# Reordering the last MLP group's seven-product steps and PSUM bank sets, and splitting the final two products across the row tails of both layers

A Trainium2 kernel in Tile, reviewed for correctness before it was run.

## The reference

~~~python
import jax, jax.numpy as jnp
from jax import lax
import numpy as np
D_MODEL = 1024
BATCH = 1
SEQ = 1024
DEPTH = 2
ROPE_THETA = 500000.0
NORM_EPS = 1e-6
Q_BLOCK = 128
D_FF = 4 * D_MODEL
N_EVEN = (DEPTH + 1) // 2
N_ODD = DEPTH // 2
A_HEADS = 8
A_HEAD_DIM = 64
A_WIDTH = A_HEADS * A_HEAD_DIM
A_ROT_DIM = A_HEAD_DIM // 4
IDX_HEADS = 16
IDX_DIM = 64
TOPK_MAX = 256
B_GROUPS = 8
B_GROUP_DIM = 64
B_WIDTH = B_GROUPS * B_GROUP_DIM
CONV_WIDTH = 3
EVEN_COLS = (A_WIDTH, A_WIDTH, A_WIDTH,
             IDX_HEADS * IDX_DIM, IDX_DIM, IDX_HEADS,
             B_WIDTH, B_WIDTH, B_WIDTH)
EVEN_IN_WIDTH = sum(EVEN_COLS)
EVEN_OUT_WIDTH = A_WIDTH + B_WIDTH
C_HEADS = 16
C_NOPE_DIM = 64
C_ROPE_DIM = 32
C_V_DIM = 64
C_Q_RANK = 384
C_KV_RANK = 256
kernel_name = 'hybrid_dsa_shortconv_mla_sandwich'
def _rms_norm(x, gain):
    xf = x.astype(jnp.float32)
    xf = xf * lax.rsqrt(jnp.mean(xf * xf, axis=-1, keepdims=True) + NORM_EPS)
    return xf.astype(x.dtype) * gain
def _rope_cos_sin(positions, rot_dim):
    inv_freq = ROPE_THETA ** (-jnp.arange(0, rot_dim, 2, dtype=jnp.float32) / rot_dim)
    ang = positions.astype(jnp.float32)[..., None] * inv_freq
    return jnp.cos(ang)[:, :, None, :], jnp.sin(ang)[:, :, None, :]
def _rotate(x, cos, sin):
    xf = x.astype(jnp.float32)
    x1, x2 = jnp.split(xf, 2, axis=-1)
    return jnp.concatenate([x1 * cos - x2 * sin, x2 * cos + x1 * sin], axis=-1).astype(x.dtype)
def _partial_rope(x, cos, sin):
    rot = 2 * cos.shape[-1]
    return jnp.concatenate([_rotate(x[..., :rot], cos, sin), x[..., rot:]], axis=-1)
def _to_blocks(a):
    b, s = a.shape[:2]
    return jnp.moveaxis(a.reshape(b, s // Q_BLOCK, Q_BLOCK, *a.shape[2:]), 1, 0)
def _from_blocks(o):
    nb, b, qb = o.shape[:3]
    return jnp.moveaxis(o, 0, 1).reshape(b, nb * qb, *o.shape[3:])
def _dsa_attention(q, k, v, q_idx, k_idx, w_idx):
    bsz, s, h, dh = q.shape
    n_blocks = s // Q_BLOCK
    top_k = min(TOPK_MAX, s // 4)
    key_pos = jnp.arange(s, dtype=jnp.int32)
    gather = jax.vmap(lambda kb, ib: kb[ib])
    def block(args):
        qb, qib, wib, start = args
        q_pos = start + jnp.arange(Q_BLOCK, dtype=jnp.int32)
        causal = key_pos[None, :] <= q_pos[:, None]
        rel = jax.nn.relu(jnp.einsum('bqhd,bsd->bqhs', qib, k_idx).astype(jnp.float32))
        score = jnp.einsum('bqhs,bqh->bqs', rel, wib)
        score = jnp.where(causal[None], score, -jnp.inf)
        _, sel = lax.top_k(score, top_k)
        valid = sel <= q_pos[None, :, None]
        k_sel = gather(k, sel)
        v_sel = gather(v, sel)
        logits = jnp.einsum('bqhd,bqkhd->bhqk', qb, k_sel).astype(jnp.float32) * (dh ** -0.5)
        logits = jnp.where(valid[:, None], logits, -jnp.inf)
        p = jax.nn.softmax(logits, axis=-1).astype(v.dtype)
        return jnp.einsum('bhqk,bqkhd->bqhd', p, v_sel).reshape(bsz, Q_BLOCK, h * dh)
    starts = jnp.arange(n_blocks, dtype=jnp.int32) * Q_BLOCK
    out = lax.map(block, (_to_blocks(q), _to_blocks(q_idx), _to_blocks(w_idx), starts))
    return _from_blocks(out)
def _short_conv(x_in, gate_b, gate_c, conv_w):
    u = gate_c * x_in
    y = lax.conv_general_dilated(u, conv_w[:, None, :].astype(u.dtype), window_strides=(1,),
                                 padding=[(CONV_WIDTH - 1, 0)],
                                 dimension_numbers=('NWC', 'WIO', 'NWC'),
                                 feature_group_count=u.shape[-1])
    return gate_b * y
def _sparse_attn_conv_mixer(h, rope_quarter, w_in, conv_w, w_out):
    cos, sin = rope_quarter
    bsz, s, _ = h.shape
    proj = h @ w_in
    offsets = np.cumsum(EVEN_COLS)[:-1].tolist()
    q, k, v, q_idx, k_idx, w_idx, gate_b, gate_c, x_in = jnp.split(proj, offsets, axis=-1)
    q = _partial_rope(q.reshape(bsz, s, A_HEADS, A_HEAD_DIM), cos, sin)
    k = _partial_rope(k.reshape(bsz, s, A_HEADS, A_HEAD_DIM), cos, sin)
    v = v.reshape(bsz, s, A_HEADS, A_HEAD_DIM)
    q_idx = _partial_rope(q_idx.reshape(bsz, s, IDX_HEADS, IDX_DIM), cos, sin)
    k_idx = _partial_rope(k_idx[:, :, None, :], cos, sin)[:, :, 0, :]
    w_idx = w_idx.astype(jnp.float32) * (IDX_HEADS ** -0.5 * IDX_DIM ** -0.5)
    attn = _dsa_attention(q, k, v, q_idx, k_idx, w_idx)
    conv = _short_conv(x_in, gate_b, gate_c, conv_w)
    return jnp.concatenate([attn, conv], axis=-1) @ w_out
def _mla_mixer(h, rope_mla, w_dq, q_norm, w_uq, w_dkv, kv_norm, w_ukv, w_o):
    cos, sin = rope_mla
    bsz, s, _ = h.shape
    q = (_rms_norm(h @ w_dq, q_norm) @ w_uq).reshape(bsz, s, C_HEADS, C_NOPE_DIM + C_ROPE_DIM)
    q_nope = q[..., :C_NOPE_DIM]
    q_rope = _rotate(q[..., C_NOPE_DIM:], cos, sin)
    kv_a = h @ w_dkv
    c_kv = _rms_norm(kv_a[..., :C_KV_RANK], kv_norm)
    k_rope = _rotate(kv_a[..., C_KV_RANK:][:, :, None, :], cos, sin)[:, :, 0, :]
    kv = (c_kv @ w_ukv).reshape(bsz, s, C_HEADS, C_NOPE_DIM + C_V_DIM)
    k_nope, v = kv[..., :C_NOPE_DIM], kv[..., C_NOPE_DIM:]
    scale = (C_NOPE_DIM + C_ROPE_DIM) ** -0.5
    key_pos = jnp.arange(s, dtype=jnp.int32)
    def block(args):
        qnb, qrb, start = args
        q_pos = start + jnp.arange(Q_BLOCK, dtype=jnp.int32)
        causal = key_pos[None, :] <= q_pos[:, None]
        logits = (jnp.einsum('bqhd,bshd->bhqs', qnb, k_nope)
                  + jnp.einsum('bqhr,bsr->bhqs', qrb, k_rope)).astype(jnp.float32) * scale
        logits = jnp.where(causal[None, None], logits, -jnp.inf)
        p = jax.nn.softmax(logits, axis=-1).astype(v.dtype)
        return jnp.einsum('bhqs,bshd->bqhd', p, v).reshape(bsz, Q_BLOCK, C_HEADS * C_V_DIM)
    starts = jnp.arange(s // Q_BLOCK, dtype=jnp.int32) * Q_BLOCK
    out = lax.map(block, (_to_blocks(q_nope), _to_blocks(q_rope), starts))
    return _from_blocks(out) @ w_o
def _squared_relu_mlp(h, w1, w2):
    return jnp.square(jax.nn.relu(h @ w1)) @ w2
def setup_inputs(seed: int = 0) -> dict:
    key = jax.random.key(seed)
    ks = jax.random.split(key, 20)
    def dense(k, shape, fan_in):
        return jax.random.normal(k, shape, jnp.float32) * (fan_in ** -0.5)
    def gain(k, shape):
        return 1.0 + 0.02 * jax.random.normal(k, shape, jnp.float32)
    return {
        'x': jax.random.normal(ks[0], (BATCH, SEQ, D_MODEL), jnp.float32),
        'positions': jnp.broadcast_to(jnp.arange(SEQ, dtype=jnp.int32), (BATCH, SEQ)),
        'norm_mix_pre': gain(ks[1], (DEPTH, D_MODEL)),
        'norm_mix_post': gain(ks[2], (DEPTH, D_MODEL)),
        'norm_ffn_pre': gain(ks[3], (DEPTH, D_MODEL)),
        'norm_ffn_post': gain(ks[4], (DEPTH, D_MODEL)),
        'even_w_in': dense(ks[5], (N_EVEN, D_MODEL, EVEN_IN_WIDTH), D_MODEL),
        'even_conv_w': dense(ks[6], (N_EVEN, CONV_WIDTH, B_WIDTH), CONV_WIDTH),
        'even_w_out': dense(ks[7], (N_EVEN, EVEN_OUT_WIDTH, D_MODEL), EVEN_OUT_WIDTH),
        'odd_w_dq': dense(ks[8], (N_ODD, D_MODEL, C_Q_RANK), D_MODEL),
        'odd_q_norm': gain(ks[9], (N_ODD, C_Q_RANK)),
        'odd_w_uq': dense(ks[10], (N_ODD, C_Q_RANK, C_HEADS * (C_NOPE_DIM + C_ROPE_DIM)), C_Q_RANK),
        'odd_w_dkv': dense(ks[11], (N_ODD, D_MODEL, C_KV_RANK + C_ROPE_DIM), D_MODEL),
        'odd_kv_norm': gain(ks[12], (N_ODD, C_KV_RANK)),
        'odd_w_ukv': dense(ks[13], (N_ODD, C_KV_RANK, C_HEADS * (C_NOPE_DIM + C_V_DIM)), C_KV_RANK),
        'odd_w_o': dense(ks[14], (N_ODD, C_HEADS * C_V_DIM, D_MODEL), C_HEADS * C_V_DIM),
        'mlp_w1': dense(ks[15], (DEPTH, D_MODEL, D_FF), D_MODEL),
        'mlp_w2': dense(ks[16], (DEPTH, D_FF, D_MODEL), D_FF),
    }
def reference(x, positions, norm_mix_pre, norm_mix_post, norm_ffn_pre, norm_ffn_post,
              even_w_in, even_conv_w, even_w_out,
              odd_w_dq, odd_q_norm, odd_w_uq, odd_w_dkv, odd_kv_norm, odd_w_ukv, odd_w_o,
              mlp_w1, mlp_w2):
    rope_quarter = _rope_cos_sin(positions, A_ROT_DIM)
    rope_mla = _rope_cos_sin(positions, C_ROPE_DIM)
    for layer in range(DEPTH):
        j = layer // 2
        hn = _rms_norm(x, norm_mix_pre[layer])
        if layer % 2 == 0:
            mix = _sparse_attn_conv_mixer(hn, rope_quarter, even_w_in[j], even_conv_w[j], even_w_out[j])
        else:
            mix = _mla_mixer(hn, rope_mla, odd_w_dq[j], odd_q_norm[j], odd_w_uq[j],
                             odd_w_dkv[j], odd_kv_norm[j], odd_w_ukv[j], odd_w_o[j])
        x = x + _rms_norm(mix, norm_mix_post[layer])
        hn = _rms_norm(x, norm_ffn_pre[layer])
        x = x + _rms_norm(_squared_relu_mlp(hn, mlp_w1[layer], mlp_w2[layer]), norm_ffn_post[layer])
    return x
_drawn_inputs = setup_inputs
def setup_inputs(seed=0):
    import zlib
    import numpy as np
    out = dict(_drawn_inputs(seed))
    spreads = {}
    factors = {'norm_mix_post': 3.107,
     'norm_ffn_pre': 3.604,
     'norm_ffn_post': 3.37,
     'odd_q_norm': 8.0,
     'odd_kv_norm': 5.176}
    for name, (base, spread) in spreads.items():
        noise = np.random.default_rng([zlib.crc32(name.encode()), seed]).standard_normal(out[name].shape)
        drawn = base * np.exp(spread * noise) if base else spread * noise
        out[name] = __import__('jax').numpy.asarray(drawn.astype(out[name].dtype))
    for name, factor in factors.items():
        out[name] = (out[name] * factor).astype(out[name].dtype)
    return out
~~~

## The kernel before

This version passed the check below.

Parts that the change does not touch are left out, as marked.

~~~python
import math
from collections import deque
from contextlib import ExitStack
import numpy as np
import concourse.bass as bass
import concourse.tile as tile
from concourse import bass_utils, mybir
from concourse._compat import with_exitstack
from concourse.masks import make_identity
F32 = mybir.dt.float32
F32R = mybir.dt.float32r
BF16 = mybir.dt.bfloat16
I32 = mybir.dt.int32
AF = mybir.ActivationFunctionType
ALU = mybir.AluOpType
AX = mybir.AxisListType
PSUM = bass.MemoryType.PSUM
P = 128
S = 1024
D = 1024
NB = S // P
EPS = 1e-6
THETA = 500000.0
BIG = 1e30
LOW = -3.4e38
TOPK = 256
PAGES, SPARE = 25, 2
LAG, MARGIN, EARLY = 2, 10, 15
class Mem:
    PAGE, PART = 8192, 2048
# ... lines 31 to 37 left out
    def __call__(self, shape, dtype, name="t"):
# ... lines 39 to 52 left out
        if self.empty and (best is None or (len(self.empty) > SPARE and self.empty[0][0] < best[0])):
            t0, tag = self.empty.popleft()
            self.low = min(self.low, len(self.empty))
            tile_ = self.pool.tile([P, self.PAGE // size], dtype, name=f"{name}_{self.clock}", tag=tag)
# ... lines 57 to 110 left out
def hybrid_kernel(ctx: ExitStack, tc: tile.TileContext, x, pos, g_mix_pre, g_mix_post, g_ffn_pre, g_ffn_post,
# ... lines 112 to 114 left out
    const = ctx.enter_context(tc.tile_pool(name="const", bufs=1))
    pages = ctx.enter_context(tc.tile_pool(name="pages", bufs=1))
    small = ctx.enter_context(tc.tile_pool(name="small", bufs=8))
    ps = ctx.enter_context(tc.tile_pool(name="ps", bufs=1, space=PSUM))
# ... lines 119 to 127 left out
    def psS(dtype=F32):
        count[0] += 1
        return ps.tile([P, 1024], dtype, name=f"psS_{count[0]}", tag="S", bufs=2)
    def psM(dtype=F32):
        count[0] += 1
        return ps.tile([P, 512], dtype, name=f"psM_{count[0]}", tag="M", bufs=3)
    def psO():
        count[0] += 1
        return ps.tile([P, 512], F32, name=f"psO_{count[0]}", tag="O", bufs=1)
    def sm(cols=1, dtype=F32, name="sm", bufs=8):
        count[0] += 1
        return small.tile([P, cols], dtype, name=f"{name}_{count[0]}", tag=f"{name}{cols}", bufs=bufs)
    idf = const.tile([P, P], F32, name="idf")
    make_identity(nc, idf)
    idr = const.tile([P, P], F32R, name="idr")
    nc.vector.tensor_copy(idr, idf)
    idb = const.tile([P, P], BF16, name="idb")
    nc.vector.tensor_copy(idb, idf)
    eps = const.tile([P, 1], F32, name="eps")
    nc.vector.memset(eps, EPS)
    tri = const.tile([P, P], BF16, name="tri")
# ... lines 149 to 151 left out
    pos_i = const.tile([P, NB], I32, name="pos_i")
    cw = const.tile([P, 12], F32, name="cw")
    nc.scalar.activation(const.tile([P, 1], F32, name="warm"), eps, AF.Sqrt)
    def bcast(vec, name, eng=None):
        n = vec.shape[-1]
        t = mem([P, n], F32, name)
        (eng or nc.gpsimd).dma_start(t, bass.AP(tensor=vec.tensor, offset=vec.offset, ap=[[0, P], [1, n]]))
        return t
    NF = 24
    tabs = const.tile([P, NB, 2, 2 * NF], F32, name="tabs")
    def rope_tables():
# ... lines 163 to 200 left out
        free(ang, k)
    def rope(eng, v, tb, off, n):
        shape = list(v.shape)
        t = mem([P, 2] + shape[1:], F32, "rope")
# ... lines 205 to 227 left out
    class Stream:
# ... lines 229 to 231 left out
        def load(self, upto):
            for j in range(len(self.raw) + self.done, min(upto, len(self.jobs))):
# ... lines 234 to 236 left out
                self.raw[j] = t
        def step(self, n=1):
            for _ in range(n):
                if self.done >= len(self.jobs):
# ... lines 241 to 251 left out
    def rstd(src, n, junk):
# ... lines 253 to 257 left out
        return r
    def prenorm(xt, gain):
        xn = mem([P, D], F32, "xn")
        r = rstd(xt, D, xn)
        nc.vector.scalar_tensor_tensor(xn, xt, r, gain, op0=ALU.mult, op1=ALU.mult)
        return xn
    def load_res(x_in, tb):
        xt = mem([P, D], F32, "xt")
        nc.sync.dma_start(xt, x_in[tb * P:(tb + 1) * P, :])
        return xt
    def residual(src, tb, gain, xt, x_out, eng=None, queue=None):
        t = mem([P, D], F32, "tt")
        r = rstd(src, D, t)
# ... lines 271 to 295 left out
    class Blocks:
        def __init__(self):
            self.t = {}
        def put(self, tb, xn, last=False):
            th, c = divmod(tb, 4)
            big = psS() if last else None
# ... lines 302 to 422 left out
    wsc = const.tile([P, NB, 16], F32, name="wsc")
# ... lines 424 to 452 left out
    def chunks(nk):
        if nk == 640:
            return [(0, 320, 0), (320, 320, 512)]
        return [(n0, max(min(512, nk - n0), 256), n0) for n0 in range(0, nk, 512)]
    def banks(s_, nk):
        return s_.rearrange("p (a b) -> p a b", b=512)[:, :, :320] if nk == 640 else s_[:, :nk]
    def like(v, nk):
        return v.rearrange("p (a b) -> p a b", b=320) if nk == 640 else v
    def score_item(c, qb, h):
        def go():
# ... lines 463 to 470 left out
            w = wsc[:, qb, c * 4 + h:c * 4 + h + 1]
            def add():
                if c == 0 and h == 0:
                    nc.vector.tensor_scalar(score[qb], r, w, None, op0=ALU.mult)
# ... lines 475 to 521 left out
    def gate_tile(fi, part):
# ... lines 523 to 526 left out
        def mms(th):
            w = gboxes[n]["w"]
            for kt in range(8):
                mm3(keep["s"][:, th * 512:(th + 1) * 512], w[:, 0, kt], w[:, 1, kt], hn.half(0, kt, th),
                    hn.half(1, kt, th), kt == 0, kt == 7)
        def last():
            s_ = keep["s"]
            free(gboxes[n]["w"])
# ... lines 535 to 572 left out
    NQ = NB - 2
    cand = const.tile([P, NQ], I32, name="cand")
    cnt = const.tile([P, NQ], F32, name="cnt")
    nmi = const.tile([P, NQ], I32, name="nmi")
    need = const.tile([P, NQ], F32, name="need")
# ... lines 578 to 594 left out
    def topk_items():
# ... lines 596 to 630 left out
        for j in range(NQ):
# ... lines 632 to 645 left out
            items.append((ties, 0.6 + 0.72 * (j + 3)))
        def end():
            free(*score_pages)
        items.append((end, 0.0))
# ... lines 650 to 678 left out
    class OutProj:
# ... lines 680 to 691 left out
        def begin(self):
# ... lines 693 to 695 left out
            self.lhs(0)
        def product(self, tb):
            s_ = self.s[tb] = psS()
            if tb + 1 < NB:
# ... lines 700 to 714 left out
        def rest(self, tb):
# ... lines 716 to 723 left out
            free(xt)
        def put(self, last=False):
            if self.lag:
                b, xn = self.lag.pop()
# ... lines 728 to 736 left out
    def unit_items(g, make):
# ... lines 738 to 780 left out
        def b_item(kb):
# ... lines 782 to 798 left out
            return go
        def end():
            while u["lag"]:
                av(*u["lag"].pop(0))
# ... lines 803 to 826 left out
    def spread(items, lo, hi):
        total = sum(w for _, w in items)
        res, at = [], 0.0
        for go, w in items:
            res.append((lo + (hi - lo) * (at + 0.5 * w) / total, go))
            at += w
        return res
    ptz = []
    cat = [[mem([P, 4, 512], F32, "cat")] for _ in range(2)]
    pr = {}
    def prep_pair(p):
        items = []
        st = pr[p] = {}
        def alloc_():
            st["q"] = mem([P, 2, S], F32R, "qs")
            st["k"] = mem([P, 2, S], F32R, "ks")
            st["l"] = mem([P, 2, S], F32R, "kl")
        items.append((alloc_, 0.1))
        def vsplit():
            st["v"] = mem([P, NB, 2, 2, 64], F32R, "vs")
            v = tok[4 + p // 2][:, :, (p % 2) * P:(p % 2 + 1) * P].rearrange("p a (h d) -> p a h d", d=64)
            split_lo(v, st["v"][:, :, :, 0], st["v"][:, :, :, 1])
        for hh in range(2):
            cs = slice((p % 2) * P + hh * 64, (p % 2) * P + hh * 64 + 64)
            def qsp(cs=cs, hh=hh):
                t = st["sp"] = mem([P, NB, P], F32R, "qsp")
                split_lo(
                    tok[p // 2][:, :, cs], t[:, :, hh * 64:hh * 64 + 64], t[:, :, 64 - hh * 64:128 - hh * 64])
            def ksp_(cs=cs, hh=hh):
                t = st["sp"] = mem([P, NB, P], F32R, "ksp")
                l = st["spl"] = mem([P, NB, P], F32R, "ksl")
                split_lo(tok[2 + p // 2][:, :, cs], t[:, :, 0:64], l[:, :, 0:64])
                for x_ in (t, l):
                    nc.gpsimd.tensor_scalar(x_[:, :, 64:128], f(x_[:, :, 0:64]), 1.0, 1.0, op0=ALU.mult, op1=ALU.mult)
            def tr(key, half, src, hh=hh):
                def go():
                    m = psM(F32R)
                    for i in range(4):
                        nc.tensor.transpose(m[:, i * P:(i + 1) * P], st[src][:, half * 4 + i], idr)
                    dst = st[key][:, hh, half * 512:(half + 1) * 512]
                    if half:
                        nc.vector.tensor_copy(dst, f(m))
                    else:
                        nc.scalar.activation(dst, f(m), AF.Copy)
                    if half:
                        free(st[src])
                return go
            items += [(qsp, 0.2), (tr("q", 0, "sp"), 0.3), (tr("q", 1, "sp"), 0.3), (ksp_, 0.2),
# ... lines 875 to 882 left out
    def unit_a(p, hh, g):
        def make():
            st = pr[p]
            def qk(dst, qb, n0, nn):
                nc.tensor.matmul(dst, st["q"][:, hh, qb * P:(qb + 1) * P], st["k"][:, hh, n0:n0 + nn],
                                 start=True, stop=False)
                nc.tensor.matmul(dst, st["q"][:, hh, qb * P:(qb + 1) * P], st["l"][:, hh, n0:n0 + nn],
                                 start=False, stop=True)
            return dict(mask=masks, qk=qk, v=lambda kb: st["v"][:, kb, hh],
                        dst=cat[g][p // 4][hh * 64:(hh + 1) * 64, p % 4, :])
        return make
    weave([(qkv_item(5, tb), 2.6) for tb in range(NB)], prep_pair(0))
    hn.free()
    GROUPS = 4
    class Mlp:
        UP, DOWN = (1, 2, 6, 5, 7, 3, 4), (1, 5, 6, 3, 7, 2, 4)
        def __init__(self, layer):
            self.layer = layer
            self.td = tc.dram_tile([7, P, 4096], F32, name=f"t_d{layer}")
            self.w1, self.w2, self.h, self.sums = {}, {}, {}, {}
            self.ready = {}
            self.tq = {}
            self.acc = [None] * 4
            self.steps = []
            for g in range(GROUPS):
                self.steps += [("up", g, n, i) for i, n in enumerate(self.UP)]
                self.steps += [("down", g, n, i) for i, n in enumerate(self.DOWN)]
            self.bank = {}
        def load(self, store, src, g, a, k):
            t = store[a, k] = mem([P, 2048], F32, "raw")
            nc.sync.dma_start(t, src[self.layer, g, a, k])
        def parts(self, v, lo_eng, keep=False):
            hi, lo = mem([P, 2048], F32R, "hi"), mem([P, 2048], F32R, "lo")
            for i, eng in enumerate(lo_eng):
                c = slice(i * 1024, (i + 1) * 1024)
                nc.scalar.activation(hi[:, c], v[:, c], AF.Copy)
                eng.tensor_tensor(lo[:, c], v[:, c], f(hi[:, c]), op=ALU.subtract)
            if not keep:
                free(v)
            return hi, lo
        def comb(self, out, a, b, op, eng=None):
            (eng or nc.vector).tensor_tensor(out, a, b, op=op)
            return out
        def flat(self, t):
            return t if len(t.shape) == 2 else t.rearrange("p a b -> p (a b)")
        def flatten(self, t):
            flat = self.flat(t)
            mem.of[id(flat)] = mem.of.pop(id(t))[:3] + (flat,)
            return flat
        def left(self, kind, g, n):
            if kind == "up":
                r, lo = self.w1, (nc.gpsimd, nc.gpsimd)
            else:
                r, lo = self.h, (nc.vector, nc.gpsimd)
            add, sub = ALU.add, ALU.subtract
            if kind == "up":
                if n == 1:
                    return self.parts(r[0, 0], lo, True)
                if n == 2:
                    res = self.parts(r[0, 1], lo, True)
                    self.comb(r[1, 0], r[0, 0], r[1, 0], sub)
                    return res
                if n == 6:
                    s2 = r["s2"] = mem([P, 2048], F32, "s2")
                    self.comb(s2, r[1, 1], r[1, 0], sub)
                    return self.parts(s2, lo, True)
                if n == 5:
                    self.comb(r[0, 0], r["s2"], r[0, 0], add)
                    res = self.parts(r.pop((0, 0)), lo)
                    self.comb(r[0, 1], r[0, 1], r["s2"], sub)
                    free(r.pop("s2"))
                    return res
                if n == 7:
                    return self.parts(r.pop((1, 0)), lo)
                if n == 3:
                    return self.parts(r.pop((0, 1)), lo)
                return self.parts(r.pop((1, 1)), lo)
            if n == 1:
                return self.parts(r[0, 0], lo, True)
            if n == 5:
                s = r["s"] = mem([P, 2048], F32, "s1")
                self.comb(s, r[1, 0], r[1, 1], add)
                return self.parts(s, lo, True)
            if n == 6:
                self.comb(r["s"], r["s"], r[0, 0], sub)
                return self.parts(r["s"], lo, True)
            if n == 3:
                self.comb(r["s"], r[0, 1], r["s"], sub)
                return self.parts(r.pop("s"), lo)
            if n == 7:
                self.comb(r[0, 0], r[0, 0], r[1, 0], sub)
                free(r.pop((1, 0)))
                return self.parts(r.pop((0, 0)), lo)
            if n == 2:
                return self.parts(r.pop((0, 1)), lo)
            return self.parts(r.pop((1, 1)), lo)
        def right(self, kind, g, n):
            add, sub = ALU.add, ALU.subtract
            if kind == "up" and g:
                return self.tq.pop((g, n))
            if kind == "up":
                lo = (nc.vector, nc.vector)
                r = self.x
                if n == 1:
                    res = self.parts(r[0, 0], lo, True)
                elif n == 2:
                    res = self.parts(r[1, 0], lo, True)
                elif n == 6:
                    t3 = r["t3"] = mem([P, 2048], F32, "t3")
                    t2 = r["t2"] = mem([P, 2048], F32, "t2")
                    self.comb(t3, r[1, 1], r[0, 1], sub)
                    self.comb(t2, t3, r[0, 0], add)
                    res = self.parts(t2, lo, True)
                elif n == 5:
                    self.comb(r[0, 1], r[0, 1], r[0, 0], sub)
                    free(r.pop((0, 0)))
                    res = self.parts(r.pop((0, 1)), lo)
                elif n == 7:
                    res = self.parts(r.pop("t3"), lo)
                elif n == 3:
                    res = self.parts(r.pop((1, 1)), lo)
                else:
                    self.comb(r["t2"], r[1, 0], r["t2"], sub)
                    free(r.pop((1, 0)))
                    res = self.parts(r.pop("t2"), lo)
                return res
            r, lo = self.w2, (nc.gpsimd, nc.gpsimd)
            if n == 1:
                return self.parts(r[0, 0], lo, True)
            if n == 5:
                self.comb(r[0, 0], r[0, 1], r[0, 0], sub)
                return self.parts(r[0, 0], lo, True)
            if n == 6:
                self.comb(r[0, 0], r[1, 1], r[0, 0], sub)
                return self.parts(r[0, 0], lo, True)
            if n == 3:
                res = self.parts(r[1, 1], lo, True)
                self.comb(r[0, 1], r[1, 1], r[0, 1], sub)
                free(r.pop((1, 1)))
                return res
            if n == 7:
                return self.parts(r.pop((0, 1)), lo)
            if n == 2:
                res = self.parts(r[1, 0], lo, True)
                self.comb(r[0, 0], r[1, 0], r[0, 0], sub)
                free(r.pop((1, 0)))
                return res
            return self.parts(r.pop((0, 0)), lo)
        def begin(self, x):
            self.x0 = x
            for a, k in ((0, 0), (0, 1)):
                self.load(self.w1, w1, 0, a, k)
        def begin_rest(self):
            for a, k in ((1, 0), (1, 1)):
                self.load(self.w1, w1, 0, a, k)
        def prep(self, s):
            if s >= len(self.steps) or s in self.ready:
                return
            kind, g, n, i = self.steps[s]
            if s == 0:
                self.x = {key: self.flatten(t) for key, t in self.x0.items()}
            self.ready[s] = self.left(kind, g, n), self.right(kind, g, n)
        def loads(self, s):
            kind, g, n, i = self.steps[s]
            if kind == "up" and g == 0 and GROUPS > 1:
                (hi, lo) = self.ready[s][1]
                nc.sync.dma_start(self.td[n - 1, :, 0:2048], f(hi))
                nc.sync.dma_start(self.td[n - 1, :, 2048:4096], f(lo))
            k2, g2, n2, i2 = self.steps[s + 2] if s + 2 < len(self.steps) else (None,) * 4
            if k2 == "up" and g2:
                t = mem([P, 2048], F32R, "th"), mem([P, 2048], F32R, "tl")
                for h in range(2):
                    nc.sync.dma_start(f(t[h]), self.td[n2 - 1, :, h * 2048:(h + 1) * 2048])
                self.tq[g2, n2] = t
            order = ((0, 0), (0, 1), (1, 1), (1, 0)) if kind == "up" else ((0, 0), (0, 1), (1, 0), (1, 1))
            if i >= 3:
                if kind == "up":
                    self.load(self.w2, w2, g, *order[i - 3])
                elif g + 1 < GROUPS:
                    self.load(self.w1, w1, g + 1, *order[i - 3])
        def product(self, s, js=range(4)):
            kind, g, n, i = self.steps[s]
            (sh, sl), (th, tl) = self.ready[s]
            new = n == 1 or n == (2 if kind == "up" else 5) or n == (5 if kind == "up" else 2)
            if new and js[0] == 0:
                if s % 2:
                    b = [psS(), psS()]
                    self.bank[1] = [b[j // 2][:, j % 2 * 512:(j % 2 + 1) * 512] for j in range(4)], b
                else:
                    self.bank[0] = [psM(), psM(), psM(), psO()], None
            bank = self.bank[s % 2][0]
            for j in js:
                for q in range(4):
                    if kind == "up":
                        a = slice((j * 4 + q) * P, (j * 4 + q + 1) * P)
                    else:
                        a = slice(q * 512 + j * P, q * 512 + (j + 1) * P)
                    b = slice(q * 512, (q + 1) * 512)
                    for m, (l, r) in enumerate(((sh, th), (sh, tl), (sl, th))):
                        nc.tensor.matmul(bank[j], l[:, a], r[:, b], start=new and q == 0 and m == 0,
                                         stop=q == 3 and m == 2, skip_group_check=True)
            if js[-1] == 3:
                free(sh, sl, th, tl)
                del self.ready[s]
        def evac(self, s, js=None):
            kind, g, n, i = self.steps[s]
            banks, pairs = self.bank[s % 2]
            units = [(slice(j, j + 1), banks[j].rearrange("p (a b) -> p a b", b=512)) for j in range(4)]
            if pairs and js is None:
                units = [(slice(2 * u, 2 * u + 2), pairs[u].rearrange("p (a b) -> p a b", b=512)) for u in range(2)]
            if js is not None:
                units = [units[j] for j in js]
            v = nc.vector
            if kind == "up":
                new = {1: (0, 0), 6: (0, 1), 5: (1, 1), 4: (1, 0)}.get(n)
                if new:
                    self.hc = getattr(self, "hc", {})
                    self.hc[new] = mem([P, 4, 512], F32, "h")
                key = new or {2: (0, 0), 3: (0, 1), 7: (1, 1)}[n]
                t = self.hc[key]
                for sl_, b in units:
                    d = t[:, sl_]
                    if n == 4:
                        nc.scalar.activation(d, b, AF.Relu)
                        v.scalar_tensor_tensor(d, b, 0.0, d, op0=ALU.max, op1=ALU.mult)
                    elif new:
                        nc.scalar.activation(d, b, AF.Copy)
                    else:
                        v.tensor_tensor(d, b, d, op=ALU.add)
                        v.scalar_tensor_tensor(d, d, 0.0, d, op0=ALU.max, op1=ALU.mult)
                if not new or n == 4:
                    self.h[key[1], key[0]] = self.flatten(t)
                return
            if g == 0 and n == 1:
                self.free_acc()
            m_, b_ = {1: (0, 0), 2: (0, 0), 6: (0, 1), 3: (0, 1), 5: (1, 1), 7: (1, 1), 4: (1, 0)}[n]
            for sl_, b in units:
                j0, cnt_ = sl_.start, sl_.stop - sl_.start
                at = self.acc[2 * m_ + j0 // 2][:, j0 % 2:j0 % 2 + cnt_, b_ * 512:(b_ + 1) * 512]
                if g == 0 and n in (1, 5, 6, 4):
                    nc.scalar.activation(at, b, AF.Copy)
                else:
                    v.tensor_tensor(at, b, at, op=ALU.add)
        def free_acc(self):
            for u in range(4):
                self.acc[u] = mem([P, 2, D], F32, "acc")
        def run(self, finish):
            last = len(self.steps) - 1
            for s in range(last):
                if s == 0:
                    self.prep(0)
                self.prep(s + 1)
                self.loads(s)
                self.product(s)
                if s == 0:
                    finish()
                self.evac(s)
        def row(self, tb):
            s = len(self.steps) - 1
            if tb < 4:
                self.product(s, [tb])
                self.evac(s, [tb])
            return self.acc[tb // 2][:, tb % 2]
    def mlp_weights(layer):
        return Mlp(layer)
    def free_cat(tb):
        if tb % 4 == 3:
            free(*cat[tb // 4])
    def lhs_a(tb):
        t = mem([P, 4, P], F32, "convt")
        nc.sync.dma_start(t, conv_d.rearrange("(f p) t -> p f t", p=P)[:, :, tb * P:(tb + 1) * P])
        yield cat[tb // 4][0][:, :, tb % 4 * P:(tb % 4 + 1) * P]
        yield t
        free(t)
    units, extra = [], []
    lead = 28.
    for p in range(4):
        at = 72.0 * p
        units += [(g, unit_a(p, hh, g)) for hh in range(2) for g in range(2)]
        if p < 3:
            extra += spread(prep_pair(p + 1), at - lead + 2, at + 72 - lead - MARGIN)
        extra.append((at + 72 - lead, lambda p=p: free(*(pr[p][key] for key in ("q", "k", "l")))))
        extra.append((at + 73, lambda p=p: free(pr[p]["v"])))
    wo = out_weights(w_out)
    extra += spread([(wo[1].step, 1.0)] * 8, 216 - lead + 20, 288 - 14 - 1)
    op = OutProj(wo, lhs_a, g_mix_post[0:1, :], g_ffn_pre[0:1, :], x, xs_d[0], free_cat, mlp_weights(0))
    extra += [(288 - 24, op.begin), (288 - 14, lambda: op.product(0))]
    extra.append((288.5 - lead, lambda: free(*mask_pages)))
    attention(units, extra, lead)
    op.rest(0)
    op.run(1)
    def mlp(op, tail):
        m = op.follow
        m.run(op.finish)
        tail(m.row, m.acc)
    qa = {}
    ck = {}
    krt = {}
    def tail0(down, acc):
        gp = bcast(g_ffn_post[0:1, :], "gp")
        gn = bcast(g_mix_pre[1:2, :], "gn")
        qn = bcast(q_norm, "qn")
        kn = bcast(kv_norm, "kn")
        wd = [[mem([P, 3, 672], F32R, "wd") for _ in range(3)] for _ in range(2)]
        def al(kt):
            return lambda: (wd[0][kt // 3][:, kt % 3], wd[1][kt // 3][:, kt % 3])
        st = Stream([("wd", w_d[kt * P:(kt + 1) * P, :], al(kt)) for kt in range(8)], ahead=2)
        st.step(2)
        kp = krt["pad"] = mem([P, 2, P], F32, "kpad")
        nc.vector.memset(kp, 0.0)
        xns, comp = {}, {}
        res, ls, sps = {}, {}, {}
        def s_down(tb):
            xts[tb] = load_res(xs_d[0], tb)
            sps[tb] = down(tb)
        def s_res(tb):
            res[tb] = residual(sps.pop(tb), tb, gp, xts.pop(tb), xs_d[1], nc.gpsimd)
            if tb % 2:
                free(acc[tb // 2])
        def s_pre(tb):
            xns[tb] = prenorm(res[tb], gn)
            free(res.pop(tb))
        def s_tr(tb):
            xn = xns.pop(tb)
            l = ls[tb] = mem([P, 2, 8, P], F32R, "lhs")
            for kh in range(2):
                m = psM()
                for i in range(4):
                    nc.tensor.transpose(m[:, i * P:(i + 1) * P], xn[:, (kh * 4 + i) * P:(kh * 4 + i + 1) * P], idf)
# ... lines 1212 to 1214 left out
        def s_mm(tb):
            l = ls.pop(tb)
            s_ = psS()
            for c0, n in ((0, 384), (384, 288)):
                o = 0 if c0 == 0 else 512
                for kt in range(8):
                    mm3(s_[:, o:o + n], l[:, 0, kt], l[:, 1, kt], wd[0][kt // 3][:, kt % 3, c0:c0 + n],
                        wd[1][kt // 3][:, kt % 3, c0:c0 + n], kt == 0, kt == 7)
            free(l)
            return s_
        def s_post(tb, s_):
# ... lines 1226 to 1230 left out
            nc.vector.tensor_copy(kr_[:, 0], s_[:, 768:800])
            rope(nc.gpsimd, kr_, tb, 16, 16)
            nc.vector.scalar_tensor_tensor(t[:, :384], s_[:, :384], rq, qn, op0=ALU.mult, op1=ALU.mult)
            nc.vector.scalar_tensor_tensor(t[:, 384:], s_[:, 512:768], rk, kn, op0=ALU.mult, op1=ALU.mult)
            nc.gpsimd.tensor_copy(k_[:, 0:32], kr_[:, 0])
            nc.gpsimd.tensor_copy(k_[:, 64:96], kr_[:, 0])
            free(kr_)
        def s_ct(tb):
# ... lines 1239 to 1244 left out
            t = comp.pop(tb)
            b = slice(tb % 4 * P, (tb % 4 + 1) * P)
            m = psM()
            for i in range(3):
                nc.tensor.transpose(m[:, i * P:(i + 1) * P], t[:, i * P:(i + 1) * P], idf)
            m2 = psM()
            for i in range(2):
                nc.tensor.transpose(m2[:, i * P:(i + 1) * P], t[:, (3 + i) * P:(4 + i) * P], idf)
# ... lines 1253 to 1259 left out
        for n in range(NB + 6):
            if 0 <= n - 2 < NB:
                s_pre(n - 2)
            if 0 <= n - 1 < NB:
                s_res(n - 1)
            if 0 <= n - 3 < NB:
                s_tr(n - 3)
            if 0 <= n - 5 < NB:
                s_ct(n - 5)
            s_ = s_mm(n - 4) if 0 <= n - 4 < NB else None
            if n < NB:
                s_down(n)
            if n == 0:
                st.step(6)
            if s_ is not None:
                s_post(n - 4, s_)
        free(gp, gn, qn, kn, kp)
        for a in wd:
            free(*a)
    mlp(op, tail0)
    uq, uv = {}, {}
    jobs = []
    def uq_alloc(c, i):
        def go():
            if i == 0:
                uq[c] = [mem([P, 3, 384], F32R, "uq") for _ in range(2)]
# ... lines 1286 to 1297 left out
    ws = Stream(jobs, ahead=3)
    ws.step(5)
    stage = [mem([P, 2, 224], F32, "qstage") for _ in range(8)]
    for t in stage:
        nc.gpsimd.memset(t, 0.0)
    for tb in range(NB):
        s_ = psS()
        for nh in range(2):
            ns = slice(nh * 512, (nh + 1) * 512)
            for kt in range(2):
                b = slice(tb % 4 * P, (tb % 4 + 1) * P)
                ct = ck[tb // 4][kt]
                mm3(s_[:, ns], ct[:, 0, b], ct[:, 1, b], uv[kt][:, 0, ns], uv[kt][:, 1, ns],
                    kt == 0, kt == 1)
        vt = mem([P, 1024], F32, "vt")
        nc.scalar.activation(vt, s_, AF.Copy)
        nc.gpsimd.dma_start(v_d[tb * P:(tb + 1) * P, :], vt)
        free(vt)
    free(uv[0], uv[1])
    def uq_item(c, tb):
        def go():
            m = psM()
            b = slice(tb % 4 * P, (tb % 4 + 1) * P)
            for kt in range(3):
                qt_ = qa[tb // 4][kt]
# ... lines 1323 to 1325 left out
            mv = m[:, :384].rearrange("p (a b) -> p a b", b=192)
            nc.scalar.activation(t[:, :, 0:128], mv[:, :, 0:128], AF.Copy, scale=96 ** -0.5)
            nc.scalar.activation(t[:, :, 160:224], mv[:, :, 128:192], AF.Copy, scale=96 ** -0.5)
            rope(nc.vector, t[:, :, 64:128].rearrange("p a (h d) -> p a h d", d=32), tb, 16, 16)
            nc.gpsimd.dma_start(q_d[tb * P:(tb + 1) * P, c * 448:(c + 1) * 448], t.rearrange("p a b -> p (a b)"))
            if tb in (1, 3, 5):
                ws.step(1)
            if tb == NB - 1:
                free(*uq[c])
# ... lines 1335 to 1355 left out
    def prep_c(p):
# ... lines 1357 to 1380 left out
        def qtr(hh, half):
            def go():
# ... lines 1383 to 1385 left out
                rows = 96 if hh == 0 else P
                cs = slice(0, 96) if hh == 0 else slice(96, 224)
                m = psM()
                for i in range(4):
                    nc.tensor.transpose(m[:rows, i * P:(i + 1) * P], q[:, half * 4 + i, cs], idf)
                b = slice(half * 512, (half + 1) * 512)
                split(m[:rows], qt[p, hh][:rows, 0, b], qt[p, hh][:rows, 1, b])
                if hh and half:
                    free(q)
            return go
# ... lines 1396 to 1398 left out
    def unit_c(p, hh, g):
        def make():
            st = pr[p]
            rows = 96 if hh == 0 else P
            if hh == 0 and p % 4 == 0:
                cat[g].append(mem([P, 4, 512], F32, "cat"))
            def qk(dst, qb, n0, nn):
# ... lines 1406 to 1408 left out
                diag = 0 <= d < nn
                nc.tensor.matmul(dst, qh, kh, start=True, stop=False)
                nc.tensor.matmul(dst, qh, kl, start=False, stop=False)
                nc.tensor.matmul(dst, ql, kh, start=False, stop=not diag)
                if diag:
                    nc.tensor.matmul(dst[:, d:d + P], idb, tri, start=False, stop=True)
            return dict(mask=None, qk=qk, v=lambda kb: st["v"][:, kb, hh],
                        dst=cat[g][p // 4][hh * 64:(hh + 1) * 64, p % 4, :])
        return make
# ... lines 1418 to 1426 left out
    for p in range(8):
# ... lines 1428 to 1431 left out
        if p < 6:
            extra.append((at + 72 - lead - EARLY, load_pair(p + 2)))
        extra.append((at + 36 - lead, lambda p=p: free(qt[p, 0])))
        extra.append((at + 72 - lead, lambda p=p: free(qt[p, 1])))
        extra.append((at + 73, lambda p=p: free(pr[p]["v"])))
    wo = out_weights(w_o)
    extra += spread([(wo[1].step, 1.0)] * 8, 504 - lead + 20, 576 - 14 - 1)
    op = OutProj(wo, lhs_c, g_mix_post[1:2, :], g_ffn_pre[1:2, :], xs_d[1], xs_d[2], free_cat, mlp_weights(1))
    extra += [(504.5 - lead, lambda: free(*kts[0], *ck[0], *ck[1])), (576.5 - lead, lambda: free(*kts[1]))]
    extra += [(576 - 24, op.begin), (576 - 14, lambda: op.product(0))]
    attention(units, extra, lead)
    op.rest(0)
    op.run(1)
    def tail1(down, acc):
        gp = bcast(g_ffn_post[1:2, :], "gp")
        for tb in range(NB - 1):
            xt = load_res(xs_d[2], tb)
            d = down(tb)
            if tb:
                free(residual(*last))
            last = (d, tb, gp, xt, out, nc.gpsimd)
        xt = load_res(xs_d[2], NB - 1)
        d = down(NB - 1)
        free(residual(*last[:5]))
        t = mem([P, D], F32, "tt")
        hs = [slice(0, 512), slice(512, 1024)]
        ss = sm(2, name="ssl")
        for i, h in enumerate(hs):
            nc.scalar.activation(t[:, h], d[:, h], AF.Square, accum_out=ss[:, i:i + 1])
        r = sm(1, name="rs")
        nc.vector.tensor_tensor(r, ss[:, 0:1], ss[:, 1:2], op=ALU.add)
        nc.scalar.activation(r, r, AF.Sqrt, bias=eps, scale=1.0 / D)
        nc.vector.reciprocal(r, r)
        for i, h in enumerate(hs):
            nc.vector.scalar_tensor_tensor(t[:, h], d[:, h], r, gp[:, h], op0=ALU.mult, op1=ALU.mult)
            nc.vector.tensor_tensor(xt[:, h], xt[:, h], t[:, h], op=ALU.add)
            (nc.sync, nc.scalar)[i].dma_start(out[(NB - 1) * P:, h], xt[:, h])
        free(xt, t, gp, *acc)
    mlp(op, tail1)
def _tiles(w, cols):
    k, n = w.shape
    return np.ascontiguousarray(w.reshape(k // P, P, n // cols, cols).transpose(2, 1, 0, 3).reshape(n // cols, P, -1))
def kernel(**inputs):
    import concourse.bacc as bacc
    a = {name: np.asarray(v) for name, v in inputs.items()}
    w_in = a["even_w_in"][0]
    uq = a["odd_w_uq"][0].reshape(384, 8, 2, 96)
    uq = np.concatenate([uq[:, :, 0, :], uq[:, :, 1, 64:], uq[:, :, 1, :64]], axis=2).reshape(384, 1536)
    ukv = a["odd_w_ukv"][0].reshape(256, 16, 2, 64)
    arrays = {
# ... lines 1482 to 1505 left out
    for name, v in arrays.items():
        v = np.ascontiguousarray(v)
        feeds[f"in_{name}"] = v
        args.append(nc.dram_tensor(f"in_{name}", v.shape, mybir.dt.from_np(v.dtype), kind="ExternalInput").ap())
    args.append(nc.dram_tensor("out_0_dram", (S, D), F32, kind="ExternalOutput").ap())
    with tile.TileContext(nc, schedule_with_timeline_sim=True) as tc:
        hybrid_kernel(tc, *args)
    r = bass_utils.run_bass_kernel_spmd(nc, [feeds], core_ids=[0])
    return r.results[0]["out_0_dram"].reshape(1, S, D)
~~~

## The change

The last of the four MLP groups gets its own product order, so that output rows 0–3 are finished two products before the end and the last two products (7 and 4) run under the tail's normalisation work. PSUM bank sets become an explicit string per step instead of step parity. The combining adds are cut in halves so that downstream work can start earlier. Layer 0's tail spreads its weight splitting over three trips, and layer 1's tail precomputes squares and gain products for rows 4–7 as soon as their right half is done.

~~~diff
--- before.py
+++ after.py
@@ -894,20 +894,24 @@
     weave([(qkv_item(5, tb), 2.6) for tb in range(NB)], prep_pair(0))
     hn.free()
     GROUPS = 4
     class Mlp:
-        UP, DOWN = (1, 2, 6, 5, 7, 3, 4), (1, 5, 6, 3, 7, 2, 4)
+        UP, DOWN = ((1, 2, 6, 5, 7, 3, 4), "ABABABA"), ((1, 5, 6, 3, 7, 2, 4), "BABABAB")
+        UP_LAST, DOWN_LAST = ((1, 2, 6, 5, 7, 4, 3), "ABABAAB"), ((2, 1, 5, 6, 3, 7, 4), "ABABABB")
         def __init__(self, layer):
             self.layer = layer
             self.td = tc.dram_tile([7, P, 4096], F32, name=f"t_d{layer}")
             self.w1, self.w2, self.h, self.sums = {}, {}, {}, {}
             self.ready = {}
             self.tq = {}
             self.acc = [None] * 4
-            self.steps = []
+            self.steps, self.sets = [], ""
             for g in range(GROUPS):
-                self.steps += [("up", g, n, i) for i, n in enumerate(self.UP)]
-                self.steps += [("down", g, n, i) for i, n in enumerate(self.DOWN)]
+                end = g == GROUPS - 1
+                for kind, (order, sets) in (("up", self.UP_LAST if end else self.UP),
+                                            ("down", self.DOWN_LAST if end else self.DOWN)):
+                    self.steps += [(kind, g, n, i) for i, n in enumerate(order)]
+                    self.sets += sets
             self.bank = {}
         def load(self, store, src, g, a, k):
             t = store[a, k] = mem([P, 2048], F32, "raw")
             nc.sync.dma_start(t, src[self.layer, g, a, k])
@@ -920,9 +924,10 @@
             if not keep:
                 free(v)
             return hi, lo
         def comb(self, out, a, b, op, eng=None):
-            (eng or nc.vector).tensor_tensor(out, a, b, op=op)
+            for c in (slice(0, 1024), slice(1024, 2048)):
+                (eng or nc.vector).tensor_tensor(out[:, c], a[:, c], b[:, c], op=op)
             return out
         def flat(self, t):
             return t if len(t.shape) == 2 else t.rearrange("p a b -> p (a b)")
         def flatten(self, t):
@@ -956,8 +961,9 @@
                     return self.parts(r.pop((1, 0)), lo)
                 if n == 3:
                     return self.parts(r.pop((0, 1)), lo)
                 return self.parts(r.pop((1, 1)), lo)
+            end = g == GROUPS - 1
             if n == 1:
                 return self.parts(r[0, 0], lo, True)
             if n == 5:
                 s = r["s"] = mem([P, 2048], F32, "s1")
@@ -967,15 +973,17 @@
                 self.comb(r["s"], r["s"], r[0, 0], sub)
                 return self.parts(r["s"], lo, True)
             if n == 3:
                 self.comb(r["s"], r[0, 1], r["s"], sub)
+                if end:
+                    free(r.pop((0, 1)))
                 return self.parts(r.pop("s"), lo)
             if n == 7:
                 self.comb(r[0, 0], r[0, 0], r[1, 0], sub)
                 free(r.pop((1, 0)))
                 return self.parts(r.pop((0, 0)), lo)
             if n == 2:
-                return self.parts(r.pop((0, 1)), lo)
+                return self.parts(r[0, 1] if end else r.pop((0, 1)), lo, end)
             return self.parts(r.pop((1, 1)), lo)
         def right(self, kind, g, n):
             add, sub = ALU.add, ALU.subtract
             if kind == "up" and g:
@@ -1021,13 +1029,16 @@
                 free(r.pop((1, 1)))
                 return res
             if n == 7:
                 return self.parts(r.pop((0, 1)), lo)
-            if n == 2:
-                res = self.parts(r[1, 0], lo, True)
+            if n == 2 and g == GROUPS - 1:
+                return self.parts(r[1, 0], lo, True)
+            if n == 2 or g == GROUPS - 1:
+                res = self.parts(r[1, 0], lo, True) if n == 2 else None
                 self.comb(r[0, 0], r[1, 0], r[0, 0], sub)
                 free(r.pop((1, 0)))
-                return res
+                if res:
+                    return res
             return self.parts(r.pop((0, 0)), lo)
         def begin(self, x):
             self.x0 = x
             for a, k in ((0, 0), (0, 1)):
@@ -1054,24 +1065,26 @@
                 for h in range(2):
                     nc.sync.dma_start(f(t[h]), self.td[n2 - 1, :, h * 2048:(h + 1) * 2048])
                 self.tq[g2, n2] = t
             order = ((0, 0), (0, 1), (1, 1), (1, 0)) if kind == "up" else ((0, 0), (0, 1), (1, 0), (1, 1))
+            if kind == "up" and g == GROUPS - 1:
+                order = ((1, 0), (0, 0), (0, 1), (1, 1))
             if i >= 3:
                 if kind == "up":
                     self.load(self.w2, w2, g, *order[i - 3])
                 elif g + 1 < GROUPS:
                     self.load(self.w1, w1, g + 1, *order[i - 3])
         def product(self, s, js=range(4)):
             kind, g, n, i = self.steps[s]
             (sh, sl), (th, tl) = self.ready[s]
-            new = n == 1 or n == (2 if kind == "up" else 5) or n == (5 if kind == "up" else 2)
+            new = n in (1, 2, 5)
             if new and js[0] == 0:
-                if s % 2:
+                if self.sets[s] == "B":
                     b = [psS(), psS()]
-                    self.bank[1] = [b[j // 2][:, j % 2 * 512:(j % 2 + 1) * 512] for j in range(4)], b
+                    self.bank["B"] = [b[j // 2][:, j % 2 * 512:(j % 2 + 1) * 512] for j in range(4)], b
                 else:
-                    self.bank[0] = [psM(), psM(), psM(), psO()], None
-            bank = self.bank[s % 2][0]
+                    self.bank["A"] = [psM(), psM(), psM(), psO()], None
+            bank = self.bank[self.sets[s]][0]
             for j in js:
                 for q in range(4):
                     if kind == "up":
                         a = slice((j * 4 + q) * P, (j * 4 + q + 1) * P)
@@ -1085,9 +1098,9 @@
                 free(sh, sl, th, tl)
                 del self.ready[s]
         def evac(self, s, js=None):
             kind, g, n, i = self.steps[s]
-            banks, pairs = self.bank[s % 2]
+            banks, pairs = self.bank[self.sets[s]]
             units = [(slice(j, j + 1), banks[j].rearrange("p (a b) -> p a b", b=512)) for j in range(4)]
             if pairs and js is None:
                 units = [(slice(2 * u, 2 * u + 2), pairs[u].rearrange("p (a b) -> p a b", b=512)) for u in range(2)]
             if js is not None:
@@ -1113,23 +1126,22 @@
                 if not new or n == 4:
                     self.h[key[1], key[0]] = self.flatten(t)
                 return
             if g == 0 and n == 1:
-                self.free_acc()
+                self.get_acc()
             m_, b_ = {1: (0, 0), 2: (0, 0), 6: (0, 1), 3: (0, 1), 5: (1, 1), 7: (1, 1), 4: (1, 0)}[n]
             for sl_, b in units:
                 j0, cnt_ = sl_.start, sl_.stop - sl_.start
                 at = self.acc[2 * m_ + j0 // 2][:, j0 % 2:j0 % 2 + cnt_, b_ * 512:(b_ + 1) * 512]
                 if g == 0 and n in (1, 5, 6, 4):
                     nc.scalar.activation(at, b, AF.Copy)
                 else:
                     v.tensor_tensor(at, b, at, op=ALU.add)
-        def free_acc(self):
+        def get_acc(self):
             for u in range(4):
                 self.acc[u] = mem([P, 2, D], F32, "acc")
         def run(self, finish):
-            last = len(self.steps) - 1
-            for s in range(last):
+            for s in range(len(self.steps) - 2):
                 if s == 0:
                     self.prep(0)
                 self.prep(s + 1)
                 self.loads(s)
@@ -1137,12 +1149,15 @@
                 if s == 0:
                     finish()
                 self.evac(s)
         def row(self, tb):
-            s = len(self.steps) - 1
+            s = len(self.steps) - 2 + tb // 2
+            if tb == 0:
+                self.prep(s + 1)
             if tb < 4:
-                self.product(s, [tb])
-                self.evac(s, [tb])
+                for j in (tb % 2 * 2, tb % 2 * 2 + 1):
+                    self.product(s, [j])
+                    self.evac(s, [j])
             return self.acc[tb // 2][:, tb % 2]
     def mlp_weights(layer):
         return Mlp(layer)
     def free_cat(tb):
@@ -1182,13 +1197,17 @@
         gp = bcast(g_ffn_post[0:1, :], "gp")
         gn = bcast(g_mix_pre[1:2, :], "gn")
         qn = bcast(q_norm, "qn")
         kn = bcast(kv_norm, "kn")
-        wd = [[mem([P, 3, 672], F32R, "wd") for _ in range(3)] for _ in range(2)]
+        wd = [[], []]
         def al(kt):
-            return lambda: (wd[0][kt // 3][:, kt % 3], wd[1][kt // 3][:, kt % 3])
+            def go():
+                if kt % 3 == 0:
+                    for w in wd:
+                        w.append(mem([P, 3, 672], F32R, "wd"))
+                return wd[0][kt // 3][:, kt % 3], wd[1][kt // 3][:, kt % 3]
+            return go
         st = Stream([("wd", w_d[kt * P:(kt + 1) * P, :], al(kt)) for kt in range(8)], ahead=2)
-        st.step(2)
         kp = krt["pad"] = mem([P, 2, P], F32, "kpad")
         nc.vector.memset(kp, 0.0)
         xns, comp = {}, {}
         res, ls, sps = {}, {}, {}
@@ -1268,10 +1287,10 @@
                 s_ct(n - 5)
             s_ = s_mm(n - 4) if 0 <= n - 4 < NB else None
             if n < NB:
                 s_down(n)
-            if n == 0:
-                st.step(6)
+            if 1 <= n <= 3:
+                st.step((2, 2, 4)[n - 1])
             if s_ is not None:
                 s_post(n - 4, s_)
         free(gp, gn, qn, kn, kp)
         for a in wd:
@@ -1443,31 +1462,43 @@
     op.rest(0)
     op.run(1)
     def tail1(down, acc):
         gp = bcast(g_ffn_post[1:2, :], "gp")
-        for tb in range(NB - 1):
-            xt = load_res(xs_d[2], tb)
+        xr = [load_res(xs_d[2], tb) for tb in range(NB)]
+        h0, h1 = slice(0, 512), slice(512, 1024)
+        ts, ss = {}, {}
+        def early(tb):
+            d = acc[tb // 2][:, tb % 2]
+            t = ts[tb] = mem([P, D], F32, "tt")
+            ss[tb] = sm(2, name="ssl")
+            nc.scalar.activation(t[:, h0], d[:, h1], AF.Square, accum_out=ss[tb][:, 1:2])
+            nc.gpsimd.tensor_tensor(t[:, h1], d[:, h1], gp[:, h1], op=ALU.mult)
+        def late(tb):
+            d = acc[tb // 2][:, tb % 2]
+            t, s_, xt = ts.pop(tb), ss.pop(tb), xr[tb]
+            j = mem([P, 512], F32, "jk")
+            nc.scalar.activation(j, d[:, h0], AF.Square, accum_out=s_[:, 0:1])
+            nc.vector.tensor_tensor(t[:, h0], d[:, h0], gp[:, h0], op=ALU.mult)
+            r = sm(1, name="rs")
+            nc.vector.tensor_tensor(r, s_[:, 0:1], s_[:, 1:2], op=ALU.add)
+            nc.scalar.activation(r, r, AF.Sqrt, bias=eps, scale=1.0 / D)
+            nc.vector.reciprocal(r, r)
+            for i, h in enumerate((h0, h1)):
+                nc.vector.scalar_tensor_tensor(xt[:, h], t[:, h], r, xt[:, h], op0=ALU.mult, op1=ALU.add)
+                (nc.sync, nc.scalar)[i if tb == NB - 1 else 0].dma_start(out[tb * P:(tb + 1) * P, h], xt[:, h])
+            free(t, j, xt)
+        for tb in range(4):
             d = down(tb)
             if tb:
-                free(residual(*last))
-            last = (d, tb, gp, xt, out, nc.gpsimd)
-        xt = load_res(xs_d[2], NB - 1)
-        d = down(NB - 1)
-        free(residual(*last[:5]))
-        t = mem([P, D], F32, "tt")
-        hs = [slice(0, 512), slice(512, 1024)]
-        ss = sm(2, name="ssl")
-        for i, h in enumerate(hs):
-            nc.scalar.activation(t[:, h], d[:, h], AF.Square, accum_out=ss[:, i:i + 1])
-        r = sm(1, name="rs")
-        nc.vector.tensor_tensor(r, ss[:, 0:1], ss[:, 1:2], op=ALU.add)
-        nc.scalar.activation(r, r, AF.Sqrt, bias=eps, scale=1.0 / D)
-        nc.vector.reciprocal(r, r)
-        for i, h in enumerate(hs):
-            nc.vector.scalar_tensor_tensor(t[:, h], d[:, h], r, gp[:, h], op0=ALU.mult, op1=ALU.mult)
-            nc.vector.tensor_tensor(xt[:, h], xt[:, h], t[:, h], op=ALU.add)
-            (nc.sync, nc.scalar)[i].dma_start(out[(NB - 1) * P:, h], xt[:, h])
-        free(xt, t, gp, *acc)
+                early(3 + tb)
+            if tb == 3:
+                early(7)
+            free(residual(d, tb, gp, xr[tb], out, nc.gpsimd))
+            if tb == 2:
+                late(4)
+        for tb in range(5, NB):
+            late(tb)
+        free(gp, *acc)
     mlp(op, tail1)
 def _tiles(w, cols):
     k, n = w.shape
     return np.ascontiguousarray(w.reshape(k // P, P, n // cols, cols).transpose(2, 1, 0, 3).reshape(n // cols, P, -1))
~~~

## The check

The check is the build for the chip, then a run in the instruction-level simulator with its race detector on. The run must end, and the outputs must be finite and agree with the reference within bounds. The ways it can end:

A. it passes
B. a data race: two accesses to the same memory (SBUF, PSUM or DRAM) that nothing orders, a PSUM bank conflict among them
C. a semaphore race: a wait that different increments can meet, or an increment or clear that is not ordered with a wait and can change what the wait sees
D. deadlock or hang: instructions wait on each other for ever, whether the build finds the cycle, the simulator stops, or the run times out
E. NaN or inf turns up in an output or on the way
F. wrong values: finite, but they differ from the reference by more than the check allows
G. a read of memory that was never written or still holds another tile's data, or an access out of bounds
H. the build refuses the kernel: no space, an operand or instruction that the hardware rules do not allow, or a check of the builder such as low-precision accumulation
I. the chip stops the program with an error

## The review, before the run

**Bank sets (least-trusted place).** With `new = n in (1, 2, 5)`, products 6, 7 and 4 must accumulate on product 1's banks, and 3 on product 5's.
- `UP` as ABABABA and `DOWN` as BABABAB reproduce the old `s % 2`, since a group has 14 steps.
- `UP_LAST` is 1A 2B 6A 5B 7A 4A 3B. The chain 1‑6‑7‑4 stays on A, and 5‑3 stays on B.
- `DOWN_LAST` is 2A 1B 5A 6B 3A 7B 4B. Product 2 is evacuated from A before 5 opens new A tiles. The chain 1‑6‑7‑4 is on B.
- Consecutive steps on one set (7 then 4) only make the matmul wait for the evacuation reading that bank. Tile orders this.
- No old A or B tile is touched after its replacement is first written, so there is no slot cycle with `bufs` 2, 3 and 1.

**Data availability in the last group.** `prep(s+1)` runs before `loads(s)` and `evac(s)`.
- Down step 0 (n=2) is prepared during up step 6. It needs `h[0,1]`, which is n=4's output, evacuated at up step 5. It also needs `w2[1,0]`, loaded at i=3 by the new `order`.
- n=1 needs `w2[0,0]` (i=4). n=5 needs `w2[0,1]` (i=5) and `h[1,0]` from up step 6, and is prepared at down step 1. n=6 needs `w2[1,1]` (i=6). All arrive in time.
- `tq` is keyed by `(g, n)` from `self.steps[s + 2]`, so swapping 4 and 3 is followed.

**In-place operands.**
- `h[0,1]` is kept at n=2 (`keep = end`), read at n=3, then freed there.
- `w2[1,0]` is kept at n=2. At n=4 the path computes `r[1,0] - r[0,0]`, where `r[0,0]` still holds the n=6 combination, then pops both. This matches the old value.
- The non-last n=4 path skips that block.
- In `UP_LAST`, n=4 pops `(1,1)` and n=3 pops `(0,1)`, which are independent.

**Halved `comb`.** Every operand is a flat `[P, 2048]`, because `h` and `x` are flattened. Elementwise in-place halves are safe.

**Rows.** `run` stops after index len−3 (n=3), so contributions 1, 2, 6 and 3 to rows 0–3 are complete.
- `row(0)` and `row(1)` finish n=7, the right half of rows 4–7. `row(2)` and `row(3)` finish n=4, the left half.
- `row(0)` prepares the last step. The operands are freed at j=3 of each step.
- The skipped `loads` calls would do nothing.

**tail1.** `early(4)` follows `down(1)`; it needs `down(0)`. `early(6)` and `early(7)` need `down(1)`. `late(4)` follows `down(2)`, which finishes rows 4 and 5. `late(5..7)` come after `down(3)`.
- The junk square in `t[:, h0]` is overwritten by `late` before it is read. `t[:, h1]` holds the gain product.
- Both columns of `ss` are written before the sum. The result `x + d*gain*r` is correct.
- Output DMAs write disjoint rows and columns.

**tail0.** Steps of 2, 2 and 4 at n=1..3 complete all eight jobs before `s_mm(0)` at n=4. `al` appends a page pair at kt 0, 3 and 6, assuming `Stream` calls each allocator once and in order. The existing `uq_alloc` relies on the same.

**Pages.** The last-group peak is at the preparation of n=5 and n=6: acc 4, ready 8, h 4, s 1, w2 4, giving 21 of 25. Ordinary groups also reach 21. At tail1 entry, acc 4, ready 4, h 1 and w2 2 plus 4.5 for `xr` and `gp` make about 15.5. In tail0 the lazy `wd` offsets the later preparation of the last step.

**Numerics.** Summation order changes, and it is still fp32 with the three-term split. The top-k choice happens before any of this.

**Small tiles.** Tag `ssl2` has 8 slots and at most four are live.

The remaining doubt is the omitted code in `Mem`, `residual` and `OutProj`. The changed interfaces look compatible, and `free_acc` has no other visible caller.

Chances: A 91%, B 1%, C 0.5%, D 2%, E 0.5%, F 2%, G 1%, H 2%, I 0%.

Forecast: A.

## The result

The version passed the check. It also gave the right result on a Trainium2 chip.

## Which parts matter

Each of these was run through the same check:

- the change without its part at lines 1186 to 1469 (from `wd = [[mem([P, 3, 672], F32R, "wd") for _ in range(3)] for _ in range(`) of the kernel before: passed the check

## Why

**Product chains and banks.** A product opens new PSUM tiles only where `new = n in (1, 2, 5)`. So 6, 7 and 4 must find the banks of 1, and 3 must find those of 5.

There are 56 steps, and the last group takes indices 42 to 55. `UP_LAST` gives 1A 2B 6A 5B 7A 4A 3B, and `DOWN_LAST` gives 2A 1B 5A 6B 3A 7B 4B, so both chains stay together. With the old `s % 2`, the last down step (55, n=4) would sit on the odd set and n=7 (54) on the even one. Product 4 would then add onto the wrong partial sums, and the up products 4 and 3 (steps 47 and 48) would be crossed in the same way, giving finite but wrong values (not run).

The Trainium skill's page "PSUM — Partial Sum Buffer" says a synchronised read in the middle of an accumulation group is allowed, and that the first matmul's flag clears the `has_written` bits, not the data, of a whole 2 KiB bank. Each `bank[j]` is 512 fp32 wide, one bank, so a start on one `j` leaves the others alone.

**PSUM slots at the tail.** Set B holds both slots of tag `S` until `row(2)`, and one of them until `row(3)` evacuates its last piece. In `tail0`, `row(3)` runs at n=3 through `s_down(3)`, and the first `psS()` of the tail is in `s_mm(0)` at n=4. The releasing reads therefore come earlier in code. Set A is fully evacuated inside `run`, before `s_tr` asks for `psM()`.

**Operands used again in place.** Product 2 now precedes product 1 in the last group. The combination of `r[1, 0]` and `r[0, 0]` had to move past n=6 (here to n=4), because n=1, 5 and 6 still need `r[0, 0]` uncombined or in its intermediate forms. `return self.parts(r[1, 0], lo, True)` leaves n=2 without combining, and the block after it combines at n=4. Had the combination stayed at n=2, product 1 would have used a changed weight block (not run). On the left side, `keep` is `end` at n=2, so `r[0, 1]` survives until n=3 subtracts from it and frees it.

**Arrival of operands.** The first down step is prepared during up step 6, before that step's evacuation. It needs `h[0, 1]`, which n=4 writes; n=4 was moved to up step 5 for this. It also needs `w2[1, 0]`, and the new `order` loads that first.

**Rows.** Products 1, 2, 6 and 3 feed rows 0–3, and all are done when `run` ends at `len(self.steps) - 2`. `row(0)` and `row(1)` add n=7 into the right halves of rows 4–7; `row(2)` and `row(3)` add n=4 into the left halves. `early(4)` comes after `down(1)`, `early(6)` and `early(7)` after `down(3)`, and `late(4)` after `down(2)`. An `early(6)` placed before `down(1)` would be ordered as a read before the add. It would miss n=7 without any race (not run).

**What the runs decide.** The full change passed and was right on a chip. The change without its tail edits also passed, so the new product order does not need the new tails. It also shows that the lazily allocated `wd` pages are not needed to fit. The runs do not test the slips above, nor the new tails over the old product order. The bodies of `Mem`, `Stream` and `residual` are mostly left out, so page handling and the once-per-job call of `al` rest on the pass.

## On a chip

This version gave the right result on a Trainium2 chip, so for that run nothing stayed open. The check counts a PSUM bank conflict as a race; same-bank PSUM access by two engines at once is what the Trainium skill's page "PSUM — Partial Sum Buffer" describes as an error with wrong data; here the evacuation and the next product that continues on one bank share a tile and are ordered.

## The review in hindsight

The forecast was right. The deciding step was writing out the bank of each product ("The chain 1‑6‑7‑4 is on B") together with the check that `w2[1,0]` is kept until n=4 and that rows 0–3 need none of the last two products.

There is one real gap, and one remark that the runs show was not needed. The sentence "No old A or B tile is touched after its replacement is first written, so there is no slot cycle" looked only at the MLP's own tiles. `s_mm` in `tail0` takes `psS()` from the same two slots that set B holds. The order of `s_down(3)` at n=3 before `s_mm(0)` at n=4 closes this, and it is visible in the printed loop.

The remark that the lazy `wd` "offsets the later preparation of the last step" suggests a page balance that matters. The run without the tail edits passed with all six pages taken at the start, so the check did not depend on it.

## What to carry to other kernels

When steps that accumulate on shared PSUM banks are reordered, write out the bank of every step and confirm that each continuing product lands on its own chain; a step-parity rule may not survive a reorder. For operands combined in place, list every later reader of each block before moving the combination. When the last steps move into a later phase, check that the phase's own tiles of the same tag come after the last read in code, and that each consumer follows the final add into what it reads.
